# A change to a kernel

A Trainium2 kernel in Tile. Each change is traced through the code before it is run; then its result is given, and at the end why.

## The inputs

From the reference program:

~~~python
D_MODEL = 1024
BATCH = 1
SEQ = 2048
DEPTH = 1
DEC_BATCH = 8
DEC_SEQ = 4
PAST_LEN = 16384
PAGE_SIZE = 128
HEAD_DIM = 64
MIX_WIDTH = D_MODEL
GROUP_WIDTH = MIX_WIDTH // 4
H_A = GROUP_WIDTH // HEAD_DIM
DK_A = HEAD_DIM
DV_A = HEAD_DIM
H_B = GROUP_WIDTH // HEAD_DIM
P_B = HEAD_DIM
N_B = 64
G_B = 2
H_C = GROUP_WIDTH // HEAD_DIM
DK_C = HEAD_DIM
DV_C = HEAD_DIM
H_D = GROUP_WIDTH // HEAD_DIM
DK_D = HEAD_DIM
DV_D = HEAD_DIM
CONV_K = 4
CHUNK = 64
D_FF = 4 * D_MODEL
EPS = 1e-6
NEG = -1e30
DEEPNORM_ALPHA = (2 * DEPTH) ** 0.25
DEEPNORM_BETA = (8 * DEPTH) ** -0.25
QK_A = H_A * DK_A
W_A = H_A * DV_A
CONV_A_CH = 2 * QK_A + W_A
W_B = H_B * P_B
CONV_B_CH = W_B + 2 * G_B * N_B
QK_C = H_C * DK_C
W_C = H_C * DV_C
QK_D = H_D * DK_D
W_D = H_D * DV_D
MIX_OUT = W_A + W_B + W_C + W_D
IN_SIZES = (CONV_A_CH, W_A, H_A, H_A,
            W_B, CONV_B_CH, H_B,
            QK_C, QK_C, W_C, W_C,
            QK_D, QK_D, W_D, W_D, H_D, H_D)
IN_DIM = sum(IN_SIZES)
~~~

The reference program's inputs, by name, type and shape:

~~~text
x_prompt: float32 [1, 2048, 1024]
x_sample: float32 [8, 4, 1024]
state_a_conv: float32 [1, 8, 3, 768]
state_a_ssm: float32 [1, 8, 4, 64, 64]
state_b_conv: float32 [1, 8, 3, 512]
state_b_ssm: float32 [1, 8, 4, 64, 64]
state_c_ssm: float32 [1, 8, 4, 64, 64]
state_d_cmem: float32 [1, 8, 4, 64, 64]
state_d_nvec: float32 [1, 8, 4, 64]
state_d_mstab: float32 [1, 8, 4]
emb_ln_g: float32 [1024]
emb_ln_b: float32 [1024]
lb_logits_c: float32 [1, 256]
w_in: float32 [1, 1024, 3860]
conv_a_w: float32 [1, 4, 768]
conv_a_b: float32 [1, 768]
a_log_a: float32 [1, 4]
dt_bias_a: float32 [1, 4]
norm_a_g: float32 [1, 256]
conv_b_w: float32 [1, 4, 512]
conv_b_b: float32 [1, 512]
a_log_b: float32 [1, 4]
dt_bias_b: float32 [1, 4]
d_skip_b: float32 [1, 4]
norm_b_g: float32 [1, 256]
norm_c_g: float32 [1, 256]
i_bias_d: float32 [1, 4]
f_bias_d: float32 [1, 4]
norm_d_g: float32 [1, 256]
w_out: float32 [1, 1024, 1024]
ln1_g: float32 [1, 1024]
ln1_b: float32 [1, 1024]
w_up: float32 [1, 1024, 4096]
w_down: float32 [1, 4096, 1024]
ln2_g: float32 [1, 1024]
ln2_b: float32 [1, 1024]
~~~

## The kernel

This version passes the check below. Parts that the changes do not touch are left out, as marked.

~~~python
from collections import deque
from contextlib import ExitStack
import numpy as np
import concourse.bass as bass
import concourse.tile as tile
from concourse import mybir
from concourse._compat import with_exitstack
F32 = mybir.dt.float32
F32R = mybir.dt.float32r
I32 = mybir.dt.int32
U32 = mybir.dt.uint32
AF = mybir.ActivationFunctionType
ALU = mybir.AluOpType
AX = mybir.AxisListType
PSUM = bass.MemoryType.PSUM
DRAM = bass.MemoryType.DRAM
D = 1024
NB = 4
TB = 512
ND = 32
NTM = TB + ND
CPB = TB // 128
FFB = 8
EPS = 1e-6
ALPHA = 2.0 ** 0.25
NEG = -1e30
BIG = 1e30
FDEC = 2
DECB = 2
LN2_POOL = 1.0
LN2_PACE = 1.0
NG = 48
NBUF = 2
SPARE = 13
EARLY_P = 6
EARLY_W = 3
SLACK = 0.03
SLACK_E = -0.3
BACK = 2.0
LATE_W = 5.0
LATE_U = 3.0
LN1_PACE = 0.1
W0_AT = 29
PUNITS = ([("rows", "", 0, 0)] + [("copy", "C", i, i) for i in range(2)] + [("copy", "C", i, 6 + i) for i in range(2)]
          + [("conv", "A", i, i) for i in range(6)] + [("gate", "A", i, 6 + i) for i in range(2)]
          + [("conv", "B", i, i) for i in range(4)] + [("gate", "B", i, 4 + i) for i in range(2)]
          + [("cf", "C", i, 0) for i in range(2)] + [("gate", "C", i, 8 + i) for i in range(2)]
          + [("copy", "D", i, i) for i in range(6)] + [("gate", "D", i, 6 + i) for i in range(2)])
NPU = len(PUNITS)
PCOL = {}
def _pcols():
    n = 0
    for name, k in (("cAw", 24), ("cAb", 6), ("cBw", 16), ("cBb", 4), ("nA", 2), ("nB", 2), ("nC", 2), ("nD", 2),
                    ("dsk", 2), ("lbl", 2), ("eg", 8), ("eb", 8), ("l1g", 8), ("l1b", 8),
                    ("gbias", 1), ("alog", 1), ("ibias", 1)):
        PCOL[name] = n
        n += k
    return n
NPAR = _pcols()
CCOL = {}
def _ccols():
    n = 0
    for name, k in (("ident", 128), ("cmask", 128), ("nlm1", 128), ("lmt", 2 * 64), ("bd32", 128), ("id32", 32), ("lmc", 6 * 64),
                    ("bones", 128), ("ones", 128), ("hsel", 2), ("sgn", 1), ("dmask", 32), ("rmask", 32),
                    ("mb", 128), ("mj", 8)):
        CCOL[name] = n
        n += k
    return n
NCON = _ccols()
def _consts():
    c = np.zeros((128, NCON), np.float32)
    i = np.arange(128)
    def put(name, a, rows=128):
        c[:rows, CCOL[name]:CCOL[name] + a.shape[1]] = a
# ... lines 75 to 78 left out
    for s in (2, 32):
        first = i[(i // s) % 2 == 0]
        lmt.append((i[:, None] // (2 * s) == first[None, :] // (2 * s)) & ((i[:, None] // s) % 2 == 1))
    for s in (1, 2, 4, 8, 16, 32):
        sec = i[(i // s) % 2 == 1]
        lmc.append((i[:, None] // (2 * s) == sec[None, :] // (2 * s)) & ((i[:, None] // s) % 2 == 0))
    put("lmt", np.concatenate(lmt, 1))
    put("lmc", np.concatenate(lmc, 1))
# ... lines 87 to 105 left out
    def __init__(self, gen):
        self.gen = gen
        self.ready = 0.0
        self.base = 0.0
        self.last = None
        self.end = 0.0
        self.full = 0.0
class _Run:
    def __init__(self):
        self.evac = []
        self.streams = {}
        self.clock = {"pe": 0.0, "act": 0.0, "dve": 0.0, "pool": 0.0, "dma": 0.0}
        self.main = _Task(None)
        self.cur = self.main
        self.moved = False
        self.held = {"dve": deque(), "pool": deque()}
    def add(self, name, gen):
        self.streams.setdefault(name, deque()).append(_Task(gen))
    def start(self, gen):
        g = _Task(gen)
        g.ready = self.clock["pe"] + 0.2
        if self._adv(g):
            self.evac.append(g)
    def _adv(self, g):
        old = self.cur
        self.cur = g
        g.base = g.ready
        g.last = None
        try:
            next(g.gen)
            if g.last is None:
                g.ready = max(g.ready, self.clock["pe"] + 0.2)
            return True
        except StopIteration:
            return False
        finally:
            self.cur = old
            self.moved = self.moved or g.last is not None
    def shared(self, eng, t0, dur):
        other = self.held["pool" if eng == "dve" else "dve"]
        while other and other[0][1] < self.clock["pe"] - 30.0:
            other.popleft()
        for a, e in other:
            if a < t0 + (0.05 if eng == "dve" else 0.0) and t0 < e:
                t0 = e
        self.held[eng].append((t0, t0 + dur))
        return t0
    def cost(self, eng, dur, lat, pair=False):
        g, c = self.cur, self.clock
        t0 = c[eng]
        if g is not self.main:
            t0 = max(t0, g.base)
# ... lines 158 to 168 left out
    def sync(self):
        m = max(self.clock.values())
        for k in self.clock:
            self.clock[k] = m
    def hold(self, us):
        g = self.cur
        g.ready = max(g.ready, self.clock["pe"]) + us
    def pace(self, us):
        g = self.cur
        g.full = max(g.full, g.ready)
        g.ready = g.end = self.clock["pe"] + us
    def join(self):
        g = self.cur
        g.ready = max(g.ready, g.full)
    def tick(self, fast=False):
        self.moved = False
        def ok(g, slack):
            return fast or g.ready <= self.clock["pe"] + slack
        live, self.evac = self.evac, []
        keep = [g for g in live if not ok(g, SLACK_E) or self._adv(g)]
        self.evac = keep + self.evac
        for q in self.streams.values():
            c = self.clock
            if not fast and max(c["dve"], c["act"]) > c["pe"] + BACK:
                break
            if q and ok(q[0], SLACK) and not self._adv(q[0]):
                q.popleft()
    def until(self, cond):
        n = 0
        while not cond():
            self.tick()
            if not self.moved:
                t = [g.ready for g in self.evac] + [q[0].ready for q in self.streams.values() if q]
                self.clock["pe"] = max([self.clock["pe"] + 0.05] + ([min(t)] if t else []))
            n += 1
            assert n < 20000
class _Eng:
    def __init__(self, run, name, eng, cost):
        self.__dict__.update(_run=run, _name=name, _eng=eng, _cost=cost)
    def __getattr__(self, fn):
        f = getattr(self._eng, fn)
        def call(*a, **k):
            r = f(*a, **k)
            out = k["out"] if "out" in k else a[0]
            n = 1
            for x in out.shape[1:]:
                n *= x
            self._run.cost(self._name, self._cost(fn, n, out, k), 0.22 if self._name == "pe" else 0.15, _pair(self._name, fn, a, k))
            return r
        return call
def _pe_cost(fn, n, out, k):
    if fn == "transpose":
        return 0.109
    if k["lhsT"].dtype == F32R:
        return 0.0065 + n * 0.0004375
    return 2 * max(n * 0.00084, 0.0042 + k["lhsT"].shape[-1] * 0.00084)
class _Lazy:
    def __init__(self, run, parts, n):
        self.run, self.parts, self.n = run, parts, n
    def __len__(self):
        return self.n
    def __getitem__(self, k):
        self.run.until(lambda: k in self.parts)
        return self.parts[k]
def _ptrs(k, names):
    return sum(1 for x in names if not isinstance(k.get(x, 0.0), (int, float, type(None))))
def _sb(x):
    return x.space == bass.MemoryType.SB
def _pair(eng, fn, a, k):
    if eng == "pool":
        return fn != "memset"
    if eng != "dve":
        return False
    if fn in ("tensor_tensor", "scalar_tensor_tensor"):
        return _sb(k["in0"]) and _sb(k["in1"])
    if fn == "tensor_tensor_scan":
        return True
    if fn == "tensor_scalar":
        return _sb(k["in0"]) and _sb(k["out"])
    if fn == "tensor_copy":
        return _sb(a[0]) and _sb(a[1])
    return False
def _dve_cost(fn, n, out, k):
    if fn in ("bn_stats", "tensor_reduce"):
        n = 1
        for x in k["in_"].shape[1:]:
            n *= x
    per = {"reciprocal": 0.00625, "tensor_tensor_scan": 0.00195, "tensor_copy": 0.00053}.get(fn, 0.00106)
    if fn == "tensor_scalar" and _sb(k["in0"]):
        per = 0.00053
    if fn == "bn_aggr":
        return 0.13
    return 0.06 + n * per + 0.06 * _ptrs(k, ("scalar", "scalar1", "scalar2"))
def _act_cost(fn, n, out, k):
    return 0.09 + n * 0.0008 + 0.08 * _ptrs(k, ("scale", "bias"))
def _pool_cost(fn, n, out, k):
    return 0.25 + n * {"tensor_tensor": 0.00214, "tensor_scalar": 0.0012, "tensor_copy": 0.0036}.get(fn, 0.001)
def _stagger(gens, gap):
    live, todo, n = [], deque(gens), 0
    while live or todo:
        if todo and n % gap == 0:
            live.append(todo.popleft())
        nxt = []
        for g in live:
            try:
                next(g)
                nxt.append(g)
            except StopIteration:
                pass
        live = nxt
        n += 1
        yield
@with_exitstack
def kernel_body(ctx: ExitStack, tc: tile.TileContext, t):
    nc = tc.nc
    R = _Run()
    cst = ctx.enter_context(tc.tile_pool(name="cst", bufs=1))
    sb1 = ctx.enter_context(tc.tile_pool(name="sb1", bufs=1))
    sb2 = ctx.enter_context(tc.tile_pool(name="sb2", bufs=2))
    sb3 = ctx.enter_context(tc.tile_pool(name="sb3", bufs=3))
    gp = ctx.enter_context(tc.tile_pool(name="gp", bufs=NG))
    sb4 = ctx.enter_context(tc.tile_pool(name="sb4", bufs=4))
    nbp = ctx.enter_context(tc.tile_pool(name="nbp", bufs=NBUF))
    a2p = ctx.enter_context(tc.tile_pool(name="a2p", bufs=6))
    a1p = ctx.enter_context(tc.tile_pool(name="a1p", bufs=7))
    b2p = ctx.enter_context(tc.tile_pool(name="b2p", bufs=3))
    b1p = ctx.enter_context(tc.tile_pool(name="b1p", bufs=12))
    psd = ctx.enter_context(tc.tile_pool(name="psd", bufs=4, space=PSUM))
    psa = ctx.enter_context(tc.tile_pool(name="psa", bufs=2, space=PSUM))
    psb = ctx.enter_context(tc.tile_pool(name="psb", bufs=2, space=PSUM))
    drp = ctx.enter_context(tc.tile_pool(name="drp", bufs=1, space=DRAM))
    V = _Eng(R, "dve", nc.vector, _dve_cost)
    S = _Eng(R, "act", nc.scalar, _act_cost)
    G = _Eng(R, "pool", nc.gpsimd, _pool_cost)
    T = _Eng(R, "pe", nc.tensor, _pe_cost)
    mult, add, sub = ALU.mult, ALU.add, ALU.subtract
    vmax, vmin = ALU.max, ALU.min
    def dma(out, in_):
        nc.sync.dma_start(out=out, in_=in_)
        R.cost("dma", 0.55, 2.5)
    def A(out, in_, func, scale=1.0, bias=0.0):
        S.activation(out=out, in_=in_, func=func, scale=scale, bias=bias)
    def ln(out, in_, scale=1.0, bias=0.0):
        A(out, in_, AF.Ln, scale, bias)
    def ex(out, in_, scale=1.0, bias=0.0):
        A(out, in_, AF.Exp, scale, bias)
    def cp(out, in_, scale=1.0):
        A(out, in_, AF.Copy if scale == 1.0 else AF.Identity, scale)
    def tt(out, a, b, op, eng=None):
        (eng or V).tensor_tensor(out=out, in0=a, in1=b, op=op)
    def ts(out, a, s1, op0, s2=None, op1=None, eng=None):
        if op1 is None:
            (eng or V).tensor_scalar(out=out, in0=a, scalar1=s1, scalar2=None, op0=op0)
        else:
            (eng or V).tensor_scalar(out=out, in0=a, scalar1=s1, scalar2=s2, op0=op0, op1=op1)
    def stt(out, a, s, b, op0, op1):
        V.scalar_tensor_tensor(out=out, in0=a, scalar=s, in1=b, op0=op0, op1=op1)
    def tvp(n, late=0.0):
        now = max(R.clock["pe"], R.cur.ready)
        v = max(R.clock["dve"], now) + _dve_cost("tensor_tensor", n, None, {})
        g = max(R.clock["pool"], now) + _pool_cost("tensor_tensor", n, None, {})
        return G if g < max(v, R.clock["pe"] + late) else V
    def cpv(out, in_, n, late=0.0):
        now = max(R.clock["pe"], R.cur.ready)
        if max(R.clock["act"], now) + _act_cost("", n, None, {}) <= max(max(R.clock["dve"], now) + _dve_cost("tensor_copy", n, None, {}), R.clock["pe"] + late):
            cp(out, in_)
        else:
            V.tensor_copy(out, in_)
    def bcf(ap, n):
        a = ap.unsqueeze(len(ap.shape))
        return a.to_broadcast(list(ap.shape) + [n])
    def bc1(ap, n):
        a = ap.unsqueeze(1)
        return a.to_broadcast([ap.shape[0], n] + list(ap.shape[1:]))
    def mm(out, lhsT, rhs, start=True, stop=True):
        T.matmul(out, lhsT=lhsT, rhs=rhs, start=start, stop=stop)
    def g2(dt=F32):
        return gp.tile([128, NTM], dt, tag="g", name="g")
    def _sub(pool, tag, width):
        def f(*shape):
            n = 1
            for x in shape:
                n *= x
            x = pool.tile([128, width], F32, tag=tag, name=tag)[:, 0:n]
            if len(shape) == 2:
                x = x.rearrange("p (a b) -> p a b", a=shape[0])
            elif len(shape) == 3:
                x = x.rearrange("p (a b c) -> p a b c", a=shape[0], b=shape[1])
            return x
        return f
# ... lines 359 to 361 left out
    tb1 = _sub(b1p, "b1", 260)
    ctx.enter_context(tc.manual_schedule())
    nc.scalar.preload_act_table_set("natural_log_exp_and_others")
    con = cst.tile([128, NCON], F32, name="con")
    par = cst.tile([128, NPAR], F32, name="par")
    lng = cst.tile([128, D], F32, name="lng")
    lnb = cst.tile([128, D], F32, name="lnb")
    def C(name, n, off=0, rows=128):
        return con[0:rows, CCOL[name] + off:CCOL[name] + off + n]
    def PR(name, i=0, rows=128):
        return par[0:rows, PCOL[name] + i:PCOL[name] + i + 1]
# ... lines 373 to 375 left out
    def tr(out, in_, k=128):
        T.transpose(out=out, in_=in_, identity=con[0:k, CCOL["ident"]:CCOL["ident"] + k])
    kzA = cst.tile([128, 4, 128], F32, name="kzA")
    kzD = cst.tile([128, 4, 128], F32, name="kzD")
    x32 = cst.tile([128, 4, 32], F32, name="x32")
    SA = cst.tile([128, 2, 2, 64], F32, name="SA")
    SB = cst.tile([128, 2, 2, 64], F32, name="SB")
    SC = cst.tile([128, 2, 2, 64], F32, name="SC")
    SD = cst.tile([128, 2, 2, 65], F32, name="SD")
    for z in (kzA, kzD, SA, SB, SC, SD):
        G.memset(z, 0.0)
    haloA = [cst.tile([128, 3], F32, name=f"haloA{i}") for i in range(6)]
    haloB = [cst.tile([128, 3], F32, name=f"haloB{i}") for i in range(4)]
    for z in haloA + haloB:
        G.memset(z, 0.0)
    epsT = cst.tile([128, 1], F32, name="epsT")
    G.memset(epsT, EPS)
    gb = cst.tile([16, 1], F32, name="gb")
    negA = cst.tile([16, 1], F32, name="negA")
    m0 = cst.tile([16, 8], F32, name="m0")
    mprev = cst.tile([16, 1], F32, name="mprev")
    lbt = cst.tile([128, 2], F32, name="lbt")
    lb1 = cst.tile([128, 2], F32, name="lb1")
    lmx = cst.tile([128, 2], F32, name="lmx")
    lse = cst.tile([128, 2], F32, name="lse")
    lsum = cst.tile([128, 2], F32, name="lsum")
    def setup():
        tt(gb, PR("gbias", 0, 16), C("sgn", 1, 0, 16), mult)
        ex(negA, PR("alog", 0, 16))
        ts(negA, negA, -1.0, mult)
        dma(m0, t["m_init"])
        G.memset(mprev, 0.0)
        lbl = par[:, PCOL["lbl"]:PCOL["lbl"] + 2]
        ts(lmx, lbl, NEG, vmax)
        tt(lse, lbl, lmx, sub)
        ex(lse, lse)
        ts(lsum, lse, 0.0, add)
        V.reciprocal(out=lsum, in_=lsum)
        tt(lse, lse, lsum, mult)
        tt(lbt, lse, lse, sub)
        ts(lb1, lbt, -1.0, mult, 1.0, add)
    hTd = [drp.tile([128, 8, TB], F32, name=f"hTd{b}") for b in range(NB)]
    yTd = [drp.tile([128, 8, TB], F32, name=f"yTd{b}") for b in range(NB)]
    ud32d = drp.tile([128, 128], F32, name="ud32d")
    hTx = drp.tile([128, 8, ND], F32, name="hTx")
    yTx = drp.tile([128, 8, ND], F32, name="yTx")
    UD_ = {}
    for b in range(NB):
        UD_[b] = {g: drp.tile([CPB, 128, k, 128], F32, name=f"U{g}{b}") for g, k in (("A", 8), ("B", 6), ("C", 10), ("D", 8))}
    UX = {g: drp.tile([128, k, ND], F32, name=f"X{g}") for g, k in (("A", 8), ("B", 6), ("C", 10), ("D", 8))}
    RB = [drp.tile([2, 16, TB], F32, name=f"RB{b}") for b in range(NB)]
    RBx = drp.tile([2, 16, ND], F32, name="RBx")
    units = []
    wst = {"nload": 0, "nsplit": 0, "cur": 0, "turn": 0}
    raws, his = {}, {}
    keys, uses, lod, kept = [], {}, {}, deque()
    def need(key, ap):
        keys.append(key)
        uses[key] = uses.get(key, 0) + 1
        units.append(ap)
    def w_get(i):
        w = sb4.tile([128, 4, 128], F32, tag="wraw", name="wraw")
        dma(w, units[i])
        raws[i] = w
    def lo_make(i, lo, w, hi, eng):
        key = keys[i]
        if key in lod:
            dma(lo.bitcast(F32), lod[key])
            return
        tt(lo, w, hi.bitcast(F32), sub, eng())
        if uses[key] > 1:
            lod[key] = drp.tile([128, 4, 128], F32, name=f"lod{len(lod)}")
            kept.append((i, key, lo))
    def lo_keep(n):
        while kept and kept[0][0] <= n:
            _, key, lo = kept.popleft()
            dma(lod[key], lo.bitcast(F32))
    def w_pump():
        cur = wst["cur"]
        while wst["nload"] < min(cur + 5, len(units)):
            i = wst["nload"]
            w_get(i)
            wst["nload"] += 1
            if wst["nsplit"] < min(cur + 3, wst["nload"]):
                w_split()
        while wst["nsplit"] < min(cur + 3, len(units)):
            w_split()
    def w_split():
        i = wst["nsplit"]
        w = raws.pop(i)
        lo_keep(i - 2)
        hi = sb4.tile([128, 4, 128], F32R, tag="whi", name="whi")
        lo = sb4.tile([128, 4, 128], F32R, tag="wlo", name="wlo")
        cpv(hi, w, 512, LATE_W - 1.0)
        lo_make(i, lo, w, hi, lambda: tvp(512, LATE_W))
        his[i] = (hi, lo)
        wst["nsplit"] += 1
    def w_first(i):
        hi = sb4.tile([128, 4, 128], F32R, tag="whi", name="whi")
        lo = sb4.tile([128, 4, 128], F32R, tag="wlo", name="wlo")
        cp(hi, raws[i])
        his[i] = (hi, lo)
    def w_rest(i, eng):
        hi, lo = his[i]
        lo_make(i, lo, raws.pop(i), hi, lambda: eng)
    def pieces(nt):
        if nt <= 512:
            return [(psd.tile([128, 512], F32, tag="d", name="pd"), 0, nt)]
        h = nt // 2
        wst["turn"] += 1
        if wst["cur"] < 2 * SPARE and wst["turn"] % 2:
            return [(pa(), 0, h), (pb(), h, nt - h)]
        return [(psd.tile([128, 512], F32, tag="d", name="pd"), 0, h), (psd.tile([128, 512], F32, tag="d", name="pd"), h, nt - h)]
    def gemm(ps, xs):
        nk = len(xs)
        first = True
        for k0 in range(0, nk, 4):
            w_pump()
            hi, lo = his.pop(wst["cur"])
            wst["cur"] += 1
            for kk in range(4):
                xh, xl = xs[k0 + kk]
                last = k0 + kk == nk - 1
                seq = ((hi, xh), (lo, xh), (hi, xl))
                for n, (w, x) in enumerate(seq):
                    for p, c0, cn in ps:
                        mm(p[:, 0:cn], w[:, kk, :], x[:, c0:c0 + cn], start=first, stop=last and n == 2)
                    first = False
                R.tick()
    def segs(ps, nt):
        out = []
        for p, c0, cn in ps:
            out.append((p[:, 0:cn], c0, c0 + cn))
        return out
    def rstd_small(dst, var, n, w, scale=1.0):
        l = sb2.tile([128, w], F32, tag="rsl", name="rsl")
        ln(l[:n], var, scale, epsT[:n])
        ex(dst, l[:n], -0.5)
    def ln_rs(mv, n, w, between=None, pool=False):
        rs = sb4.tile([128, w], F32, tag=f"brs{w}", name="brs")
        v = sb4.tile([128, w], F32, tag=f"bv{w}", name="bv")
        y2 = sb4.tile([128, w], F32, tag=f"by2{w}", name="by2")
        nm = sb4.tile([128, w], F32, tag=f"bnm{w}", name="bnm")
        ln(rs[:n], mv[:n, :, 1], 1.0, epsT[:n])
        ex(rs[:n], rs[:n], -0.5)
        ts(v[:n], mv[:n, :, 1], EPS, add, eng=G if pool else None)
        if pool:
            ts(v[:n], v[:n], -0.5, mult, eng=G)
            tt(y2[:n], rs[:n], rs[:n], mult, G)
            tt(y2[:n], y2[:n], v[:n], mult, G)
            ts(y2[:n], y2[:n], 1.5, add, eng=G)
            tt(rs[:n], y2[:n], rs[:n], mult, G)
            ts(nm[:n], mv[:n, :, 0], -1.0, mult, eng=G)
            tt(nm[:n], nm[:n], rs[:n], mult, G)
            return rs, nm
# ... lines 531 to 537 left out
    done = {"h": set(), "mix": set(), "ln1": set(), "ln2": set(), "tm": set()}
    hT = {}
    XS = {}
    pend = {}
    accs = {}
    def split_kt(st, k, nt):
        hi = g2(F32R)
        lo = g2(F32R)
        cpv(hi[:, 0:nt], st[:, 0:nt], nt)
        tt(lo[:, 0:nt], st[:, 0:nt], hi[:, 0:nt].bitcast(F32), sub, tvp(nt))
        return hi, lo
    def split_next(key):
        if not pend[key]:
            return
        k, st, nt = pend[key].popleft()
        XS[key].append(split_kt(st, k, nt))
    def queue_set(key, tiles, nt):
        pend[key] = deque((k, x, nt) for k, x in enumerate(tiles))
        XS[key] = []
    def fin_set(key):
        R.until(lambda: key in pend)
        while pend[key]:
            split_next(key)
        return XS.pop(key)
    def aff(out, in_, sc, bi, n, pool=False):
        now = max(R.clock["pe"], R.cur.ready)
        c = [(max(R.clock["act"], now) + 0.25 + n * 0.0008, 0), (max(R.clock["dve"], now) + 0.2 + n * 0.00106, 1)]
        if pool:
            c.append((max(R.clock["pool"], now) + 0.13 + n * 0.0013, 2))
        e = min(c)[1]
        if e == 0:
            A(out, in_, AF.Identity, sc, bi)
        else:
            ts(out, in_, sc, mult, bi, add, G if e == 2 else V)
    def affine_t(out, p, k, g, b_, i):
        if i % 2:
            A(out, p, AF.Identity, PR(g, k), PR(b_, k))
        else:
            ts(out, p, PR(g, k), mult, PR(b_, k), add)
    def ln0_start():
        tiles = [(t["x_sample"], ND)] + [(t["x_prompt"][i * 128:i * 128 + 128, :], 128) for i in range(CPB)]
        xs = []
        mvA = sb2.tile([128, CPB, 2], F32, tag="bmv4", name="bmv")
        mvB = sb2.tile([128, 1, 2], F32, tag="bmv", name="bmv")
        V.memset(mvA, 1.0)
        for src, n in tiles:
            x = [g2(), g2()]
            for half in range(2):
                dma(x[half][:n, 0:512], src[:, half * 512:half * 512 + 512])
            xs.append(x)
        w_get(0)
        dma(con, t["consts"])
        w_get(2)
        dma(par, t["params"])
        w_get(1)
        w_get(3)
        wst["nload"] = wst["nsplit"] = 4
        for i, ((src, n), x) in enumerate(zip(tiles, xs)):
            st = sb2.tile([128, 2, 6], F32, tag="bst", name="bst")
            for half in range(2):
                V.bn_stats(out=st[:n, half, :], in_=x[half][:n, 0:512])
            V.bn_aggr(out=mvA[:n, i, :] if i < CPB else mvB[:, 0, :], in_=st[:n])
# ... lines 600 to 608 left out
                A(xv, xv, AF.Identity, r_, m_)
            else:
                ts(xv, xv, r_, mult, m_, add, G if e == "g" else V)
        w_first(2)
        w_rest(0, G)
        w_rest(2, V)
        xs = xs[1:] + xs[:1]
        px = psa.tile([128, 512], F32, tag="a", name="pa_")
        hx = g2()
        pv = px[:, 0:8 * ND].rearrange("p (k t) -> p k t", k=8)
        hv = hx[:, 0:8 * ND].rearrange("p (k t) -> p k t", k=8)
        XS["P", 0] = []
        wst["cur"] = 0
        psu = [pieces(NTM) for _ in range(2)]
        def first(k):
            if k in (0, 1):
                w_first(2 * k + 1)
                w_rest(2 * k + 1, G)
            xh, xl = XS["P", 0][k]
            for u in range(2):
                hi, lo = his[2 * u + k // 4]
                seq = ((hi, xh), (lo, xh), (hi, xl))
                for n, (w, x) in enumerate(seq):
                    for p, c0, cn in psu[u]:
                        mm(p[:, 0:cn], w[:, k % 4, :], x[:, c0:c0 + cn], start=k == 0 and n == 0, stop=k == 7 and n == 2)
        for k in range(8):
            half, j = k // 4, k % 4
# ... lines 636 to 646 left out
            V.tensor_copy(h[:, TB:NTM], hv[:, k, :])
            XS["P", 0].append(split_kt(h, k, NTM))
            dma(hTd[0][:, k, :], h[:, 0:TB])
            if k > 1:
                first(k - 2)
            if k == 5:
                for i in range(4, 8):
                    w_get(i)
                wst["nload"] = 8
        w_split()
        w_split()
        setup()
        first(6)
        first(7)
        for i in range(4):
            his.pop(i)
        wst["cur"] = 4
        R.sync()
        for u in range(2):
            R.start(u_wrap(0, u, u_gen(0, u, psu[u], NTM)))
    def ln0(b):
        hT[b] = [g2() for _ in range(8)]
        def one(i):
            x = [g2(), g2()]
            for half in range(2):
                dma(x[half][:, 0:512], t["x_prompt"][b * TB + i * 128:b * TB + i * 128 + 128, half * 512:half * 512 + 512])
            yield
            yield
            yield
            st = sb2.tile([128, 2, 6], F32, tag="bst", name="bst")
            for half in range(2):
                V.bn_stats(out=st[:, half, :], in_=x[half][:, 0:512])
            mv = sb2.tile([128, 1, 2], F32, tag="bmv", name="bmv")
            V.bn_aggr(out=mv[:, 0, :], in_=st)
            yield
            rs, nm = ln_rs(mv, 128, 1)
            yield
            for half in range(2):
                ts(x[half][:, 0:512], x[half][:, 0:512], rs, mult, nm, add, G)
            yield
            yield
            for half in range(2):
                p = psd.tile([128, 512], F32, tag="d", name="pd")
                for j in range(4):
                    tr(p[:, j * 128:j * 128 + 128], x[half][:, j * 128:j * 128 + 128])
                for j in range(4):
                    k = half * 4 + j
                    affine_t(hT[b][k][:, i * 128:i * 128 + 128], p[:, j * 128:j * 128 + 128], k, "eg", "eb", j)
                yield
        yield from _stagger([one(i) for i in range(CPB)], 5)
        for k in range(8):
            dma(hTd[b][:, k, :], hT[b][k][:, 0:TB])
        queue_set(("P", b), hT[b], TB)
        for k in range(EARLY_P):
            yield
            split_next(("P", b))
    def y_pre(b):
        nt = NTM if b == FDEC else TB
        need = [(b, "a"), (b, "b")] + ([("x", "a"), ("x", "b")] if b == FDEC else [])
        while not all(x in done["mix"] for x in need):
            yield
        st = []
        for k in range(8):
            st.append(load_kt(yTd[b], yTx, k, nt))
            yield
        queue_set(("W", b), st, nt)
        for k in range(EARLY_W):
            split_next(("W", b))
            yield
    def load_kt(src, srcx, k, nt):
        st = g2()
        dma(st[:, 0:TB], src[:, k, :])
        if nt > TB:
            dma(st[:, TB:nt], srcx[:, k, :])
        return st
    TSB = {}
    def sgm(z, nt):
        a = g2()
        V.tensor_scalar(out=a[:, 0:nt].bitcast(I32), in0=z[:, 0:nt].bitcast(I32), scalar1=0x7fffffff, scalar2=None, op0=ALU.bitwise_and)
        yield None
        ex(a[:, 0:nt], a[:, 0:nt], -1.0)
        ln(a[:, 0:nt], a[:, 0:nt], 1.0, 1.0)
        yield None
        stt(a[:, 0:nt], z[:, 0:nt], 0.0, a[:, 0:nt], vmin, sub)
        yield None
        ex(a[:, 0:nt], a[:, 0:nt])
        yield a
    def store_u(b, g, slot, z, nt):
        dma(UD_[b][g][:, :, slot, :].rearrange("c p t -> p c t"), z[:, 0:TB].rearrange("p (c t) -> p c t", c=CPB))
        if nt > TB:
            dma(UX[g][:, slot, :], z[:, TB:nt])
    def evac_copy(ps, nt, scale=1.0):
        z = g2()
        for p, a, e in segs(ps, nt):
            cp(z[:, a:e], p, scale)
        return z
    def u_copy(b, ps, nt, g, slot, scale=1.0):
        z = evac_copy(ps, nt, scale)
        R.hold(1.0)
        yield
        store_u(b, g, slot, z, nt)
    def u_gate(b, ps, nt, g, slot, norm, silu):
# ... lines 749 to 751 left out
        if silu:
            if norm is None:
                tt(z[:, 0:nt], z[:, 0:nt], a[:, 0:nt], mult, tvp(nt, LATE_U))
            else:
                stt(z[:, 0:nt], z[:, 0:nt], norm, a[:, 0:nt], mult, mult)
# ... lines 757 to 761 left out
    def u_conv(b, ps, nt, g, j):
# ... lines 763 to 768 left out
        if nt > TB:
            rx = sb4.tile([128, 8, 7], F32, tag="prx", name="prx")
            dma(rx[:, :, 0:3], t[cs_i][j * 128:j * 128 + 128])
        for p, a, e in segs(ps, nt):
            if a < TB:
                e1 = min(e, TB)
                cp(r[:, 3 + a:3 + e1], p[:, 0:e1 - a])
            if e > TB:
                a1 = max(a, TB)
                cp(rx[:, :, 3:7], p[:, a1 - a:e - a].rearrange("p (b t) -> p b t", b=8))
        z = g2()
        yield
# ... lines 781 to 796 left out
        for a in sgm(z, nt):
            yield
        tt(z[:, 0:nt], z[:, 0:nt], a[:, 0:nt], mult, tvp(nt, LATE_U))
        if g == "A" and j < 4:
            yield
            A(a[:, 0:nt], z[:, 0:nt], AF.Square)
# ... lines 803 to 835 left out
    RW = cst.tile([128, NTM], F32, name="RW")
    G.memset(RW, 0.0)
    def u_rows(b, ps, nt):
# ... lines 839 to 922 left out
        pp = psd.tile([128, 512], F32, tag="d", name="pd")
# ... lines 924 to 926 left out
        if nt > TB:
            px = psd.tile([128, 512], F32, tag="d", name="pd")
            tr(px[0:ND, 0:128], rw[:, TB:nt])
        todo = [("p", pp, 128, CPB)] + ([("x", px, ND, 1)] if nt > TB else [])
        for nm, q, n, cc in todo:
            qv = q[:n, 0:cc * 128].rearrange("p (c k) -> p c k", c=cc)
            tsb = cst.tile([128, cc, 16], F32, name=f"tsb{b}{nm}")
            be = cst.tile([128, cc, 4], F32, name=f"be{b}{nm}")
            eg = cst.tile([128, cc, 4], F32, name=f"eg{b}{nm}")
            we = cst.tile([128, cc, 12], F32, name=f"we{b}{nm}")
            em = cst.tile([128, cc, 4], F32, name=f"em{b}{nm}")
# ... lines 938 to 944 left out
    def u_gen(b, u, ps, nt):
        kind, g, i, slot = PUNITS[u]
        if kind == "rows":
            return u_rows(b, ps, nt)
        if kind == "cf":
            return u_cf(b, ps, nt, i)
        if kind == "conv":
            return u_conv(b, ps, nt, g, i)
        if kind == "copy":
            return u_copy(b, ps, nt, g, slot, 0.125 if (g, slot) in (("D", 2), ("D", 3)) else 1.0)
        return u_gate(b, ps, nt, g, slot, None if g == "B" else PR("n" + g, i), g in "AB")
# ... lines 956 to 978 left out
        m.tsb, m.be, m.eg, m.we, m.em = (x[:n, c, :] for x in q)
        return m
    def loadE(m, k0):
        E = m.t2(4, 128)
        n = m.n
        dma(E[:n, :, 0:n], m.rb[k0:k0 + 4, :].partition_broadcast(n))
        return E
    def maskE(m, E):
        n = m.n
        tt(E[:n, :, 0:n], E[:n, :, 0:n], bc1(m.mask, 4), add, tvp(4 * n))
    def expE(m, E, k0):
        n = m.n
        for k in range(4):
            ex(E[:n, k, 0:n], E[:n, k, 0:n], 1.0, m.tsb[:, 4 + k0 + k:5 + k0 + k])
    def load_rs(m, k0):
        if m.dec:
            e = m.t1(4, ND)
            dma(e, m.rs[k0:k0 + 4, :].partition_broadcast(128))
        else:
            e = m.t1(2, 128)
            for h in range(2):
                dma(e[64 * h:64 * h + 64], m.rs[k0 + h:k0 + 4:2, :].partition_broadcast(64))
        return e
    def dma_s(out, in_):
        nc.sync.dma_start(out=out, in_=in_)
        R.cost("dma", 0.55, 0.0)
    def dup(m, src):
        d = m.t1(4, ND)
        fs = []
        for p_ in range(2):
            for h in range(2):
                fs.append(lambda p_=p_, h=h: dma_s(d[64 * p_:64 * p_ + 64, h:4:2, :], src[64 * h:64 * h + 64, :, :]))
        return d, fs
    def spaced(fs):
        for f in fs:
            yield
            f()
        R.hold(2.5)
        yield
    def xpand(m, q):
        x = m.t2(4, 4, ND)
        mb = C("mb", 128).rearrange("p (b t) -> p b t", b=4)
        for b2 in range(4):
            tt(x[:, b2], q, bc1(mb[:, b2, :], 4), mult, tvp(128))
        return x
    def decay_x(e):
        dc = sb2.tile([128, 4, 4], F32, tag="xdc", name="xdc")
        for p_ in range(2):
            sl = slice(64 * p_, 64 * p_ + 64)
            ev = e[sl].rearrange("p k (b a t) -> p b k a t", a=2, t=4)
            V.tensor_copy(dc[sl], ev[:, :, :, p_, 3])
        return dc
    def load_st(src, w):
        out, fs = [], []
        for i in range(2):
            x = g2()[:, 0:8 * w].rearrange("p (b k v) -> p b k v", b=2, k=4)
            fs.append(lambda x=x, i=i: dma_s(x, src[:, 2 * i:2 * i + 2]))
            out += [x[:, 0], x[:, 1]]
        return out, fs
# ... lines 1038 to 1054 left out
    def rms_y(m, o4, psp, gate, y):
# ... lines 1056 to 1058 left out
        ss = sb2.tile([128, 4], F32, tag="ss", name="ss")
        yield
        V.tensor_reduce(out=ss[:n], in_=sq[:n], axis=AX.X, op=add)
        rs = sb2.tile([128, 4], F32, tag="rs", name="rs")
# ... lines 1063 to 1071 left out
    def pa():
        return psa.tile([128, 512], F32, tag="a", name="pa_")
    def pb():
        return psb.tile([128, 512], F32, tag="b", name="pb_")
    def st_update(Sx, dec, p, w):
        d = bcf(dec, 2 * w)
        sv = Sx.rearrange("p i h v -> p i (h v)")
        tt(sv, sv, d, mult)
        pv = p[:, 0:4 * w].rearrange("p (i h v) -> p i h v", i=2, h=2)
        for h in range(2):
            sl = slice(64 * h, 64 * h + 64)
            tt(Sx[sl, :, h, :], Sx[sl, :, h, :], pv[sl, :, h, :], add)
    def f4(x):
        return x.rearrange("p h v -> p (h v)")
    def gen_A(m):
# ... lines 1087 to 1090 left out
        la = sb1.tile([128, 6, 128], F32, tag="laA", name="laA")
# ... lines 1092 to 1095 left out
        E = loadE(m, 0)
# ... lines 1097 to 1124 left out
        U = ta2(4, 128)
        for h in range(4):
            stt(U[:n, h, 0:n], pk[:n, h * n:h * n + n], m.be[:, h:h + 1], E[:n, h, 0:n], mult, mult)
        X = ta2(4, 128)
# ... lines 1129 to 1134 left out
        at = E
        tt(at[:n, :, 0:n], pq[:n, 0:4 * n].rearrange("p (h r) -> p h r", h=4), E[:n, :, 0:n], mult)
        yield
        if not dec:
# ... lines 1139 to 1146 left out
            def fetch(q):
                if q < 8:
                    nb[q] = nbp.tile([128, 4, 4, 32], F32, tag="nb", name="nb")
                    dma(nb[q].rearrange("p k h r -> p (k h r)"), rows[:, 4 * q:4 * q + 4].rearrange("b k c -> b (k c)").unsqueeze(1).to_broadcast([4, 32, 512]))
# ... lines 1151 to 1173 left out
        for li, s in lv:
# ... lines 1175 to 1177 left out
            Q = ta1(4, 64)
# ... lines 1179 to 1207 left out
            X = ta2(4, 128)
# ... lines 1209 to 1258 left out
    def gen_B(m):
# ... lines 1260 to 1262 left out
        la = sb1.tile([128, 8, 128], F32, tag="laC", name="laC")[:, 0:4]
# ... lines 1264 to 1267 left out
        E = loadE(m, 4)
# ... lines 1269 to 1296 left out
        at = E
# ... lines 1298 to 1357 left out
    def gen_C(m):
# ... lines 1359 to 1361 left out
        la = sb1.tile([128, 8, 128], F32, tag="laC", name="laC")
# ... lines 1363 to 1384 left out
        dg = sb2.tile([128, 4], F32, tag="dgC", name="dgC")
        V.tensor_copy(dg[:n], pd[:n, 0:4])
        at = tb2(4, 128)
# ... lines 1388 to 1426 left out
        yield from _stagger([level(li, s) for li, s in enumerate(lv)], 1)
# ... lines 1428 to 1440 left out
        else:
# ... lines 1442 to 1445 left out
            dc = sb2.tile([128, 2], F32, tag="dcC", name="dcC")
# ... lines 1447 to 1478 left out
    def gen_D(m):
# ... lines 1480 to 1483 left out
        la = sb1.tile([128, 8, 128], F32, tag="laC", name="laC")[:, 0:6]
# ... lines 1485 to 1488 left out
        E = loadE(m, 8)
# ... lines 1490 to 1513 left out
        at = E
# ... lines 1515 to 1543 left out
        dn = sb2.tile([128, 4], F32, tag="dnD", name="dnD")
# ... lines 1545 to 1570 left out
            def store(k, y):
                def go(ready):
                    R.cur.ready = ready
                    R.hold(1.0)
                    yield
                    dma(m.yT[:, k:k + 2, :], y[:, :, 0:m.n])
                    if mark:
                        done["mix"].add(mark)
                R.start(go(R.cur.ready))
# ... lines 1580 to 1584 left out
        def fed(i):
            g = {gen_A: "A", gen_B: "B", gen_C: "C", gen_D: "D"}[jobs[i][3]]
            return left[jobs[i][0]][""] == left[jobs[i][0]][g] == 0
# ... lines 1588 to 1607 left out
    def u_wrap(b, u, g):
        yield from g
        left[b][PUNITS[u][1]] -= 1
    left = {b: {g: sum(x[1] == g for x in PUNITS) for g in ("", "A", "B", "C", "D")} for b in range(NB)}
    def do_P(b, xs, nt):
        for u in range(2 if b == 0 else 0, NPU):
            if b == NB - 1 and u == W0_AT:
                do_W(0, fin_set(("W", 0)), f_nt(0))
                XS["F", 0] = {}
                R.start(ln1(0, f_nt(0)))
            ps = pieces(nt)
            gemm(ps, xs)
            R.start(u_wrap(b, u, u_gen(b, u, ps, nt)))
    def w_evac(ps, nt, acc, st):
        for p, a, e in segs(ps, nt):
            stt(acc[:, a:e], st[:, a:e], ALPHA, p, mult, add)
        yield
    def do_W(b, xs, nt):
        acc = accs[b] = []
        st = deque(load_kt(hTd[b], hTx, d, nt) for d in range(2))
        for d in range(8):
            if d + 2 < 8:
                st.append(load_kt(hTd[b], hTx, d + 2, nt))
            ps = pieces(nt)
            gemm(ps, xs)
            acc.append(g2())
            R.start(w_evac(ps, nt, acc[d], st.popleft()))
    def tok_tiles(nt):
        out = [(i * 128, 128) for i in range(min(nt, TB) // 128)]
        if nt > TB:
            out.append((TB, ND))
        return out
    def lnp():
        if len(done["mix"]) < 2 * NB + 2:
            return psd.tile([128, 512], F32, tag="d", name="pd")
        lnp.n += 1
        return pa() if lnp.n % 2 else pb()
    lnp.n = 0
    def to_tm(acc, c0, n, x, mv, pace=None):
        st = sb2.tile([128, 2, 6], F32, tag="bst", name="bst")
        for half in range(2):
            p = lnp()
            for j in range(4):
                tr(p[:n, j * 128:j * 128 + 128], acc[half * 4 + j][:, c0:c0 + n])
            cp(x[half][:n, 0:512], p[:n])
            V.bn_stats(out=st[:n, half, :], in_=p[:n])
            if pace:
                R.pace(pace)
            yield
        V.bn_aggr(out=mv, in_=st[:n])
    def ln1(b, nt):
        acc = accs[b]
        out = XS["F", b]
        tiles = tok_tiles(nt)
        w = len(tiles)
        mv = sb2.tile([128, w, 2], F32, tag=f"bmvL{w}", name="bmv")
# ... lines 1664 to 1688 left out
        def one(k):
            hot.append(k)
            p = lnp()
            for i in range(CPB):
                tr(p[:, i * 128:i * 128 + 128], xs[i][k // 4][:, k % 4 * 128:k % 4 * 128 + 128])
            yield
            aff(acc[k][:, 0:TB], p, PR("l1g", k), PR("l1b", k), TB)
            hot.remove(k)
            while k > 5 and len(out) < 6 or "all_P" not in done:
                yield
            yield
            out[k] = split_kt(acc[k], k, nt)
# ... lines 1701 to 1706 left out
    def ln2(b, nt):
        acc = accs[b]
        tiles = tok_tiles(nt)
        w = len(tiles)
        mv = sb2.tile([128, w, 2], F32, tag=f"bmvL{w}", name="bmv")
# ... lines 1712 to 1735 left out
                def store(dst, xv, ready):
                    R.cur.ready = ready
                    yield
                    dma(dst, xv)
# ... lines 1740 to 1743 left out
    def end_stats(acc, d, tiles, px, st):
        while d // 4 not in px:
            yield
        for i, (c0, n) in enumerate(tiles):
            tr(px[d // 4][i][:, d % 4 * 128:d % 4 * 128 + 128], acc[d][:, c0:c0 + 128])
        yield
        for i in range(len(tiles)):
            V.bn_stats(out=st[i][:, d, :], in_=px[d // 4][i][:, d % 4 * 128:d % 4 * 128 + 128])
    def ln2_end(b, tiles, px, st):
        mv = sb2.tile([128, 2, 2], F32, tag="bmvE", name="bmv")
# ... lines 1754 to 1756 left out
        def pre(i, half):
            x = g2()[:, 0:512]
            stt(x, px[half][i], mv[:, i, 0:1], lng[:, half * 512:half * 512 + 512], sub, mult)
            xs[i, half] = x
        def put(i, half, x):
            c0 = b * TB + tiles[i][0]
            dma(t["y_prompt"][c0:c0 + 128, half * 512:half * 512 + 512], x)
# ... lines 1764 to 1776 left out
    def r_evac(ps, nt, out):
        r = g2()
        for p, a, e in segs(ps, nt):
            A(r[:, a:e], p, AF.Relu)
        yield
        tt(r[:, 0:nt], r[:, 0:nt], r[:, 0:nt], mult, tvp(nt))
        hi = g2(F32R)
        cpv(hi[:, 0:nt], r[:, 0:nt], nt)
        lo = g2(F32R)
        tt(lo[:, 0:nt], r[:, 0:nt], hi[:, 0:nt].bitcast(F32), sub, tvp(nt))
        out.append((hi, lo))
    def d_evac(ps, nt, acc, first):
        for p, a, e in segs(ps, nt):
            if first:
                stt(acc[:, a:e], acc[:, a:e], ALPHA, p, mult, add)
            else:
                tt(acc[:, a:e], acc[:, a:e], p, add)
        yield
    def f_nt(b):
        return NTM if b == FDEC else TB
    def do_F(b):
# ... lines 1798 to 1801 left out
        def up(c):
            ps = pieces(nt)
            gemm(ps, xs)
            R.start(r_evac(ps, nt, r2[c]))
        for c in range(FFB):
# ... lines 1807 to 1822 left out
            if b == NB - 1 and c == FFB - 1:
                px, st = {}, [sb2.tile([128, 8, 6], F32, tag="bstE", name="bst") for _ in range(2)]
                tiles = tok_tiles(nt)
                def tail(ps, d):
                    yield from d_evac(ps, nt, acc[d], False)
                    yield
                    yield from end_stats(acc, d, tiles[2:], px, st)
                for q in range(2):
                    for d in range(8):
                        ps = [(psd.tile([128, 512], F32, tag="d", name="pd"), q * 256, 256)]
# ... lines 1833 to 1847 left out
    def fill_units():
        def half(name, u):
            for k in range(2):
                need((name, u, k), t[name][u, k])
        W = lambda: [half("w_out_u", d) for d in range(8)]
# ... lines 1853 to 1887 left out
_OUT = {
# ... lines 1889 to 1894 left out
_KP = [0, 2, 1, 3]
# ... lines 1896 to 1908 left out
    def unit(x):
        nk = x.shape[0] // 512
        return f(x.reshape(nk, 4, 128, -1, 128).transpose(3, 0, 2, 1, 4))
# ... lines 1912 to 1916 left out
    def put(name, v):
        p[:v.shape[0], PCOL[name]:PCOL[name] + v.shape[1]] = v
    def tl(v):
        return v.reshape(-1, 128).T
# ... lines 1921 to 1941 left out
    def st(x):
        return f(x.reshape(4, 2, 4, 64, -1).transpose(1, 3, 0, 2, 4).reshape(128, 4, 4, -1))
# ... lines 1944 to 1949 left out
    def ps(x):
        y = np.stack([x[64 * h:64 * h + 64, :, h] for h in range(2)])
        return np.ascontiguousarray(y.transpose(2, 0, 1, 3).reshape(1, 1, 4, 64, -1))
    def ss(x):
        return np.ascontiguousarray(x.reshape(2, 64, 4, 4, -1).transpose(2, 0, 3, 1, 4).reshape(1, 8, 4, 64, -1))
# ... lines 1955 to 1964 left out
def kernel(**inputs):
# ... lines 1966 to 1970 left out
    for name, a in lay.items():
        arrays[f"in_{name}_dram"] = a
        t[name] = nc.dram_tensor(f"in_{name}_dram", a.shape, mybir.dt.from_np(a.dtype), kind="ExternalInput").ap()
    for name, shape in _OUT.items():
        t[name] = nc.dram_tensor(f"out_{name}_dram", shape, F32, kind="ExternalOutput").ap()
# ... lines 1976 to 1980 left out
~~~

## The check

Each version is built for the chip and then run in the instruction-level simulator with its race detector on. The run must end, and the outputs must be finite and agree with the reference within bounds. A version can fail by a data race, a semaphore race, a deadlock, NaN or inf, wrong values, a read of memory that it has not written, or a refusal by the build. The simulator fills memory that was never written with NaN and refuses most reads of bytes that still belong to an earlier tile. Tile gives a tile its slot at its first write; tiles of one tag take their slots in the order in which the code first writes them, while other ready work may be reordered; a deadlock over slots is found when the kernel is built. The race detector takes semaphore waits and drains, with what follows from them, as order. Queue order serves between TensorE's matmuls and transposes, except in the row-tile case below; on another engine it does not order a compute instruction's write after an earlier compute instruction's read, whatever the distance. It also counts as data races, when nothing orders them, two engines on one PSUM bank and 32-partition quadrant, reads included; two matmuls from different row tiles of one tiling mode into one bank and quadrant; and two Pool instructions in which different Q7 cores both read or both write the same 16 partitions, the cores being counted from each operand's start partition. A wait on an engine's compute instruction covers its earlier compute instructions. Most reads of SBUF or PSUM bytes last written under another tensor's name are refused, padding included.

## Change 1, to the kernel above

~~~diff
--- before.py
+++ after.py
@@ -41,6 +41,7 @@
 LATE_U = 3.0
 LN1_PACE = 0.1
 W0_AT = 29
+KEEP = {"w_in_u": 2}
 PUNITS = ([("rows", "", 0, 0)] + [("copy", "C", i, i) for i in range(2)] + [("copy", "C", i, 6 + i) for i in range(2)]
           + [("conv", "A", i, i) for i in range(6)] + [("gate", "A", i, 6 + i) for i in range(2)]
           + [("conv", "B", i, i) for i in range(4)] + [("gate", "B", i, 4 + i) for i in range(2)]
@@ -288,6 +289,8 @@
     sb3 = ctx.enter_context(tc.tile_pool(name="sb3", bufs=3))
     gp = ctx.enter_context(tc.tile_pool(name="gp", bufs=NG))
     sb4 = ctx.enter_context(tc.tile_pool(name="sb4", bufs=4))
+    wrp = ctx.enter_context(tc.tile_pool(name="wrp", bufs=3))
+    wlp = ctx.enter_context(tc.tile_pool(name="wlp", bufs=5))
     nbp = ctx.enter_context(tc.tile_pool(name="nbp", bufs=NBUF))
     a2p = ctx.enter_context(tc.tile_pool(name="a2p", bufs=6))
     a1p = ctx.enter_context(tc.tile_pool(name="a1p", bufs=7))
@@ -428,33 +431,40 @@
     units = []
     wst = {"nload": 0, "nsplit": 0, "cur": 0, "turn": 0}
     raws, his = {}, {}
-    keys, uses, lod, kept = [], {}, {}, deque()
+    keys, uses, made, lod, kept = [], {}, {}, {}, deque()
     def need(key, ap):
         keys.append(key)
         uses[key] = uses.get(key, 0) + 1
         units.append(ap)
     def w_get(i):
-        w = sb4.tile([128, 4, 128], F32, tag="wraw", name="wraw")
+        w = wrp.tile([128, 4, 128], F32, tag="wraw", name="wraw")
         dma(w, units[i])
-        raws[i] = w
-    def lo_make(i, lo, w, hi, eng):
+        lo = None
+        if keys[i] in lod:
+            lo = wlp.tile([128, 4, 128], F32R, tag="wlo", name="wlo")
+            dma(lo.bitcast(F32), lod[keys[i]])
+        raws[i] = (w, lo)
+    def lo_make(i, hi, eng):
+        w, lo = raws.pop(i)
+        if lo is not None:
+            return lo
+        lo = wlp.tile([128, 4, 128], F32R, tag="wlo", name="wlo")
+        tt(lo, w, hi.bitcast(F32), sub, eng())
         key = keys[i]
-        if key in lod:
-            dma(lo.bitcast(F32), lod[key])
-            return
-        tt(lo, w, hi.bitcast(F32), sub, eng())
-        if uses[key] > 1:
-            lod[key] = drp.tile([128, 4, 128], F32, name=f"lod{len(lod)}")
+        made[key] = made.get(key, 0) + 1
+        if made[key] == KEEP.get(key[0], 1) and uses[key] > made[key]:
             kept.append((i, key, lo))
+        return lo
     def lo_keep(n):
         while kept and kept[0][0] <= n:
             _, key, lo = kept.popleft()
+            lod[key] = drp.tile([128, 4, 128], F32, name=f"lod{len(lod)}")
             dma(lod[key], lo.bitcast(F32))
     def w_pump():
         cur = wst["cur"]
+        lo_keep(cur)
         while wst["nload"] < min(cur + 5, len(units)):
-            i = wst["nload"]
-            w_get(i)
+            w_get(wst["nload"])
             wst["nload"] += 1
             if wst["nsplit"] < min(cur + 3, wst["nload"]):
                 w_split()
@@ -462,22 +472,17 @@
             w_split()
     def w_split():
         i = wst["nsplit"]
-        w = raws.pop(i)
-        lo_keep(i - 2)
         hi = sb4.tile([128, 4, 128], F32R, tag="whi", name="whi")
-        lo = sb4.tile([128, 4, 128], F32R, tag="wlo", name="wlo")
-        cpv(hi, w, 512, LATE_W - 1.0)
-        lo_make(i, lo, w, hi, lambda: tvp(512, LATE_W))
-        his[i] = (hi, lo)
+        cpv(hi, raws[i][0], 512, LATE_W - 1.0)
+        his[i] = (hi, lo_make(i, hi, lambda: tvp(512, LATE_W)))
         wst["nsplit"] += 1
     def w_first(i):
         hi = sb4.tile([128, 4, 128], F32R, tag="whi", name="whi")
-        lo = sb4.tile([128, 4, 128], F32R, tag="wlo", name="wlo")
-        cp(hi, raws[i])
-        his[i] = (hi, lo)
+        cp(hi, raws[i][0])
+        his[i] = (hi, None)
     def w_rest(i, eng):
-        hi, lo = his[i]
-        lo_make(i, lo, raws.pop(i), hi, lambda: eng)
+        hi, _ = his[i]
+        his[i] = (hi, lo_make(i, hi, lambda: eng))
     def pieces(nt):
         if nt <= 512:
             return [(psd.tile([128, 512], F32, tag="d", name="pd"), 0, nt)]
@@ -590,7 +595,6 @@
         w_get(2)
         dma(par, t["params"])
         w_get(1)
-        w_get(3)
         wst["nload"] = wst["nsplit"] = 4
         for i, ((src, n), x) in enumerate(zip(tiles, xs)):
             st = sb2.tile([128, 2, 6], F32, tag="bst", name="bst")
@@ -612,6 +616,7 @@
         w_first(2)
         w_rest(0, G)
         w_rest(2, V)
+        w_get(3)
         xs = xs[1:] + xs[:1]
         px = psa.tile([128, 512], F32, tag="a", name="pa_")
         hx = g2()
@@ -650,9 +655,9 @@
             if k > 1:
                 first(k - 2)
             if k == 5:
-                for i in range(4, 8):
+                for i in range(4, 7):
                     w_get(i)
-                wst["nload"] = 8
+                wst["nload"] = 7
         w_split()
         w_split()
         setup()
@@ -694,12 +699,12 @@
                     affine_t(hT[b][k][:, i * 128:i * 128 + 128], p[:, j * 128:j * 128 + 128], k, "eg", "eb", j)
                 yield
         yield from _stagger([one(i) for i in range(CPB)], 5)
+        queue_set(("P", b), hT[b], TB)
         for k in range(8):
             dma(hTd[b][:, k, :], hT[b][k][:, 0:TB])
-        queue_set(("P", b), hT[b], TB)
-        for k in range(EARLY_P):
-            yield
-            split_next(("P", b))
+            yield
+            if k < EARLY_P:
+                split_next(("P", b))
     def y_pre(b):
         nt = NTM if b == FDEC else TB
         need = [(b, "a"), (b, "b")] + ([("x", "a"), ("x", "b")] if b == FDEC else [])
~~~

### Trace

1. The diff, hunk by hunk.
 - `KEEP = {"w_in_u": 2}` sets after how many makings a low part is stored.
 - Pools `wrp` (bufs=3) and `wlp` (bufs=5) are added; tags `wraw` and `wlo` leave `sb4`, `whi` stays there with 4.
 - `w_get` may also load a low part from `lod` into a `wlo` tile; `raws[i]` becomes `(w, lo)`.
 - `lo_make` pops `raws`, returns the loaded low part or makes one, counts in `made`, and fills `kept`.
 - `lo_keep` now creates the DRAM tile and the `lod` entry, and is called as `lo_keep(cur)` at the head of `w_pump`.
 - `w_split`, `w_first`, `w_rest` follow the new signatures.
 - `ln0_start`: `w_get(3)` moves behind `w_rest(2, V)`; at k == 5 only units 4 to 6 are fetched, with `nload` = 7.
 - `ln0`: `queue_set` comes before the stores to `hTd`, which are interleaved with yields and splits.

2. Space. Each tile is 4 * 128 * 4 = 2048 bytes per partition. Before: `wraw` 4 + `wlo` 4 = 8 tiles. After: 3 + 5 = 8 tiles. The sum is unchanged.

3. Unpacking. `cpv(hi, raws[i][0], ...)` and `cp(hi, raws[i][0])` read the raw tile before `lo_make` runs `w, lo = raws.pop(i)`. `w_first` leaves `(hi, None)`; is None ever multiplied? Unit 0 is completed by `w_rest(0, G)` and 2 by `w_rest(2, V)`; units 1 and 3 by `w_rest(2 * k + 1, G)` for k = 0, 1 at the start of `first(k)`, before its matmuls read `his`. The call `w_first(0)` lies in the lines left out of ln0_start; `w_rest` needs `his[0]`, so it stands before. That closes.

4. `wraw` with three slots, in code order. `w_get(0)`, `w_get(2)`, `w_get(1)` hold three. `w_rest(0)` and `w_rest(2)` are the last reads of two, so `w_get(3)` finds one free; live are 1 and 3. `first(0)` at k = 2 and `first(1)` at k = 3 finish them. At k = 5, `for i in range(4, 7)` takes three. Two `w_split()` calls finish 4 and 5; live is 6.
 First `w_pump`, cur = 4: nload 7 < 9, so get 7 (live 6, 7), then nsplit 6 < min(7, 8), so split 6; get 8 (live 7, 8); nsplit 7 is not below 7. At cur = 5: get 9 (live 7, 8, 9), split 7. A middle trip: get cur+4 with cur+2 and cur+3 live, which is three, then split cur+2. At the end the gets stop at `len(units)` and the splits run out. Three slots suffice. Fetching unit 7 at k = 5, as before, would have asked for a fourth; `range(4, 7)` avoids it.

5. `whi`: order 0, 2, 1, 3, then 4 and 5. The readers of 0 and 2 are `first(0)` to `first(3)`, all written before the two `w_split()` calls. Split 6 comes after `first(7)`. Four slots serve.

6. `wlo` with five slots at the start. Order 0, 2, 1, 3, 4, 5. The sixth needs 0 or 2 released. Would `kept` hold them? The first pump, `lo_keep(cur)` with cur = 4, comes only after both splits, so a kept low part of units 0 to 3 would still owe its store when the code first writes the sixth tile. `made[key] == KEEP.get(key[0], 1)` decides: `half` builds the key as `(name, u, k)`, and the first pass gives made = 1. With the name `"w_in_u"` the limit is 2, so nothing is kept. The name's line is in the left-out part of fill_units; the printed sibling is `half("w_out_u", d)`, of the same form. The suspicion closes on that spelling, which the printed text does not itself show.

7. `wlo` in the steady state. At pump(cur), the matmuls of cur-1 are already in the code, and a kept low part with index at most cur is stored first. If every unit is in `lod`, live are cur to cur+3, and get(cur+4) makes five. If units are made, only cur to cur+2 are live. Can the mixture exceed five? Let unit i be the first loaded. At cur = i-4, `lo[i]` is written, then `lo[i-2]`; at i-3, `lo[i+1]`, then `lo[i-1]`; at i-1, `lo[i+3]` needs a slot while i-1, i, i+1, i+2 live: five in all, and `lo[i-2]` is free. First writes are out of unit order, so a strict ring would ask for `lo[i]`, still live. Slots are taken from a free pool, so the released slot of i-2 serves. `gp` tiles, too, are released in a different order than they are written. It closes.

8. Is every `lod` entry written before it is read? `lod[key] = drp.tile(...)` is followed at once by `dma(lod[key], lo.bitcast(F32))`; `w_get` looks at `lod` only after that, so the load is a tracked read after a write of one DRAM tile. The Trainium skill's DMA page says that two DMAs on one queue are not ordered and that the completion semaphore is; Tile places that wait from the dependence. The name `f"lod{len(lod)}"` is evaluated before insertion, so it stays unique. A key fetched before its storing is made again; equality with KEEP holds only once, so it is not stored twice.

9. Is the kept tile still whole at the store? `lo` of unit i is stored at pump(i), before its own matmuls, and is in `his` until then. `kept` fills in ascending order past unit 3, so its head does not block. The value is the same fp32r difference as in the making, so results do not change. Operands: subtract on VectorE or GpSimd with SBUF operands, DMA SBUF to DRAM without a cast thanks to `bitcast(F32)`. Legal.

10. `ln0`. `fin_set` can now pass as soon as `pend` holds the key, while stores to `hTd[b]` are outstanding. Is `hTd[b]` read unwritten? It is read in `do_W(b)`, which takes the mixer output of block b, made from the units of `do_P(b)`: 33 units of 8 ticks each, while at most eight generator steps remain. `split_next` on an emptied deque returns at `if not pend[key]`, so the later `XS` lookup is not reached after `XS.pop`. This closes unless the stream is starved for a whole block.

11. Does the late store strain `gp`? Before, each `hT` tile was freed at its split; now at the later of split and store. In the normal order store k precedes split k, so the peak is as before. Only an early `fin_set` would leave up to seven more tiles for a few steps, against 48 slots. The DMA latency in `R.cost` may space the steps by about 3 us, some 25 us in all, against 33 units of roughly 5.5 us. No failure follows, though the exact occupancy depends on lines left out.

12. Do the moved DMAs wait on something later? `w_get(3)` waits for the Pool and Vector reads of `w_rest`, which depend on loads issued earlier. Loads into `wlo` wait for matmuls of cur-1, earlier in code. No backward wait appears.

13. Weighing. No certain fault was found. The riskiest new access is the load of `lo[cur+4]` in `w_get` into the fifth `wlo` slot; it is closed by the count cur to cur+4 with `lo_keep(cur)` ahead of the gets. What remains is the spelling of the KEEP name and `gp` occupancy. The forecast is a pass.

Verdict before the run: it passes the check (chance of passing: 80 in 100).

### Result

The version passed the check. It also gave the right result on a Trainium2 chip.

## Why change 1 passed

A near version deadlocked:

~~~text
DeadlockException: Deadlock detected!
Tile wlo_441 (needed by I-442, InstDMACopy from kernel.py::309) is waiting for a slot of tag 'wlo' (without tag= or offset=, a tile's tag is its name) of pool 'wp' (bufs=6); all of that tag's slots are held by wlo_215, wlo_219, wlo_223, wlo_226, wlo_435, wlo_438.
If the tiles on a line above must be live at the same time, raise bufs= for their tag or give some of them another tag.
  line 1977, in kernel: with tile.TileContext(nc) as tc:
~~~

From that version to this one (the hunks that bear on the fault; 5 others are left out):

~~~diff
--- before.py
+++ after.py
@@ -42,5 +42,5 @@
 LN1_PACE = 0.1
 W0_AT = 29
-WBUF = 6
+KEEP = {"w_in_u": 2}
 PUNITS = ([("rows", "", 0, 0)] + [("copy", "C", i, i) for i in range(2)] + [("copy", "C", i, 6 + i) for i in range(2)]
           + [("conv", "A", i, i) for i in range(6)] + [("gate", "A", i, 6 + i) for i in range(2)]
@@ -431,5 +432,5 @@
     wst = {"nload": 0, "nsplit": 0, "cur": 0, "turn": 0}
     raws, his = {}, {}
-    keys, uses, lod, kept = [], {}, {}, deque()
+    keys, uses, made, lod, kept = [], {}, {}, {}, deque()
     def need(key, ap):
         keys.append(key)
@@ -437,21 +438,22 @@
         units.append(ap)
     def w_get(i):
-        hi = wp.tile([128, 4, 128], F32R, tag="whi", name="whi")
-        lo = wp.tile([128, 4, 128], F32R, tag="wlo", name="wlo")
+        w = wrp.tile([128, 4, 128], F32, tag="wraw", name="wraw")
+        dma(w, units[i])
+        lo = None
         if keys[i] in lod:
-            dma(hi.bitcast(F32), units[i])
+            lo = wlp.tile([128, 4, 128], F32R, tag="wlo", name="wlo")
             dma(lo.bitcast(F32), lod[keys[i]])
-            src = hi
-        else:
-            dma(lo.bitcast(F32), units[i])
-            src = lo
-        his[i] = (hi, lo, src)
-    def lo_make(i, eng):
-        hi, lo, src = his[i]
-        if src is hi:
-            return
-        tt(lo, lo.bitcast(F32), hi.bitcast(F32), sub, eng())
-        if uses[keys[i]] > 1:
-            kept.append((i, keys[i], lo))
+        raws[i] = (w, lo)
+    def lo_make(i, hi, eng):
+        w, lo = raws.pop(i)
+        if lo is not None:
+            return lo
+        lo = wlp.tile([128, 4, 128], F32R, tag="wlo", name="wlo")
+        tt(lo, w, hi.bitcast(F32), sub, eng())
+        key = keys[i]
+        made[key] = made.get(key, 0) + 1
+        if made[key] == KEEP.get(key[0], 1) and uses[key] > made[key]:
+            kept.append((i, key, lo))
+        return lo
     def lo_keep(n):
         while kept and kept[0][0] <= n:
@@ -461,23 +463,25 @@
     def w_pump():
         cur = wst["cur"]
-        lo_keep(cur + 1)
-        while wst["nload"] < min(cur + WBUF, len(units)):
+        lo_keep(cur)
+        while wst["nload"] < min(cur + 5, len(units)):
             w_get(wst["nload"])
             wst["nload"] += 1
-            if wst["nsplit"] < min(cur + 4, wst["nload"]):
+            if wst["nsplit"] < min(cur + 3, wst["nload"]):
                 w_split()
-        while wst["nsplit"] < min(cur + 4, len(units)):
+        while wst["nsplit"] < min(cur + 3, len(units)):
             w_split()
     def w_split():
         i = wst["nsplit"]
-        hi, lo, src = his[i]
-        cpv(hi, src.bitcast(F32), 512, LATE_W - 1.0)
-        lo_make(i, lambda: tvp(512, LATE_W))
+        hi = sb4.tile([128, 4, 128], F32R, tag="whi", name="whi")
+        cpv(hi, raws[i][0], 512, LATE_W - 1.0)
+        his[i] = (hi, lo_make(i, hi, lambda: tvp(512, LATE_W)))
         wst["nsplit"] += 1
     def w_first(i):
-        hi, lo, src = his[i]
-        cp(hi, src.bitcast(F32))
+        hi = sb4.tile([128, 4, 128], F32R, tag="whi", name="whi")
+        cp(hi, raws[i][0])
+        his[i] = (hi, None)
     def w_rest(i, eng):
-        lo_make(i, lambda: eng)
+        hi, _ = his[i]
+        his[i] = (hi, lo_make(i, hi, lambda: eng))
     def pieces(nt):
         if nt <= 512:
@@ -652,7 +656,7 @@
                 first(k - 2)
             if k == 5:
-                for i in range(4, 8):
+                for i in range(4, 7):
                     w_get(i)
-                wst["nload"] = 8
+                wst["nload"] = 7
         w_split()
         w_split()
~~~

The most fragile place is the start, where the low parts of units 0, 2, 1, 3 and then 4 and 5 take slots before the first `w_pump`. Six tiles go through the five `wlo` slots. `first(3)` is the last matmul group to read 0 and 2, so they can be released, unless a store to `lod` is still owed. The line `if made[key] == KEEP.get(key[0], 1) and uses[key] > made[key]:` with `KEEP = {"w_in_u": 2}` stops the first making from owing one.

The near version appended to `kept` on `if uses[keys[i]] > 1:`, and the store came only from `lo_keep(cur + 1)` inside `w_pump`, after the prologue. It also wrote `wlo` already in `w_get`, and fetched `range(4, 8)` at k == 5.

Its message fits. wlo_215, wlo_219, wlo_223 and wlo_226 are likely units 0, 2, 1, 3, with gaps where the DMAs of `con` and `par` stand. wlo_435 and wlo_438 are likely units 4 and 5, and wlo_441 the load of unit 6. Units 0 and 2 had no matmul left by then; their store, issued only by the later pump, held the slots.

In this version `w_get` takes a `wlo` slot only for a key already in `lod`. The slot rule comes from the message.

The trace in hindsight. Step 6 looked at the right place: six low parts over five slots, and whether a kept part owes a store that only the later pump issues. In the near version it did, there with six slots and a seventh tile, whose first write is itself a DMA ahead of that store in the same engine's written order under `tc.manual_schedule()`.

Step 10 is false in "33 units of 8 ticks each", and step 11 in "33 units of roughly 5.5 us": `PUNITS` sums to 31 (1 + 4 + 8 + 6 + 4 + 8), consistent with `W0_AT = 29`. The margin is still ample.

Step 3 rested on a left-out `w_first(0)`, step 6 on a left-out key name, step 11 on unseen occupancy. The pass settles that no slot deadlock follows from them. The mixed count of five in step 7 recounts correctly.

To carry over. Under `tc.manual_schedule()`, when a tile's release depends on a deferred store, check that the store is issued in code before a first write on the same engine needs that slot, counting the prologue apart from the steady loop.
